# A change to a kernel

A Trainium2 kernel in Tile for eight cores. Each change is traced through the code before it is run; then its result is given, and at the end why.

## The reference

~~~python
import jax, jax.numpy as jnp
from jax import lax
import numpy as np
D_MODEL = 1024
BATCH = 1
SEQ = 512
DEPTH = 1
GLA_HEADS = 4
GLA_QK = D_MODEL // 2
GLA_V = D_MODEL
GLA_DK = GLA_QK // GLA_HEADS
GLA_DV = GLA_V // GLA_HEADS
GLA_LOWRANK = 16
GLA_LOGIT_NORM = 16.0
HGRN_EXPAND = 128
HGRN_HEADS = D_MODEL // HGRN_EXPAND
HGRN_K = D_MODEL
HGRN_V = D_MODEL
HGRN_DV = HGRN_V // HGRN_HEADS
D_FF = ((8 * D_MODEL // 3 + 255) // 256) * 256
CONV_W = 3
CHUNK = 64
EPS = 1e-6
IN_SIZES = (GLA_QK, GLA_QK, GLA_V, GLA_V, GLA_LOWRANK,
            HGRN_K, HGRN_K, HGRN_V, HGRN_V, D_MODEL, D_MODEL)
D_IN = sum(IN_SIZES)
kernel_name = "hybrid_gla_hgrn2_convffn_adaln"
def rmsnorm(x, w):
    x32 = x.astype(jnp.float32)
    return x32 * lax.rsqrt(jnp.mean(x32 * x32, axis=-1, keepdims=True) + EPS) * w.astype(jnp.float32)
def chunk_gated_linear_attn(q, k, v, log_g, scale):
    B, T, H, dk = q.shape
    dv = v.shape[-1]
    N = T // CHUNK
    def blk(t):
        return t.astype(jnp.float32).reshape(B, N, CHUNK, H, t.shape[-1]).transpose(0, 3, 1, 2, 4)
    q, k, v, log_g = blk(q) * scale, blk(k), blk(v), blk(log_g)
    b = jnp.cumsum(log_g, axis=3)
    b_ref = b[..., CHUNK // 2 - 1:CHUNK // 2, :]
    b_last = b[..., -1:, :]
    causal = jnp.tril(jnp.ones((CHUNK, CHUNK), dtype=bool))
    scores = jnp.einsum('bhnik,bhnjk->bhnij', q * jnp.exp(b - b_ref), k * jnp.exp(b_ref - b))
    scores = jnp.where(causal, scores, 0.0)
    o_intra = jnp.einsum('bhnij,bhnjv->bhniv', scores, v)
    chunk_state = jnp.einsum('bhnjk,bhnjv->bhnkv', k * jnp.exp(b_last - b), v)
    chunk_decay = jnp.exp(b_last[..., 0, :])
    def step(S, inp):
        d, u = inp
        return d[..., None] * S + u, S
    _, S_prev = lax.scan(step, jnp.zeros((B, H, dk, dv), jnp.float32),
                         (jnp.moveaxis(chunk_decay, 2, 0), jnp.moveaxis(chunk_state, 2, 0)))
    S_prev = jnp.moveaxis(S_prev, 0, 2)
    o_inter = jnp.einsum('bhnik,bhnkv->bhniv', q * jnp.exp(b), S_prev)
    return (o_intra + o_inter).transpose(0, 2, 3, 1, 4).reshape(B, T, H, dv)
def token_mixer(h, w_in, w_gk2, b_gk2, gla_norm_w, lb, hgrn_norm_w, w_out):
    B, T, _ = h.shape
    proj = h @ w_in
    idx = np.cumsum(np.array(IN_SIZES))[:-1].tolist()
    gq, gk, gv, gg, glr, hq, hf, hi, hg, ma, mb = jnp.split(proj, idx, axis=-1)
    def heads(t, n):
        return t.reshape(B, T, n, t.shape[-1] // n)
    log_alpha = jax.nn.log_sigmoid((glr @ w_gk2 + b_gk2).astype(jnp.float32)) / GLA_LOGIT_NORM
    o_a = chunk_gated_linear_attn(heads(gq, GLA_HEADS), heads(gk, GLA_HEADS), heads(gv, GLA_HEADS),
                                  heads(log_alpha, GLA_HEADS), GLA_DK ** -0.5)
    y_a = (rmsnorm(o_a, gla_norm_w) * jax.nn.silu(heads(gg, GLA_HEADS))).reshape(B, T, GLA_V)
    sf = jax.nn.sigmoid(hf.astype(jnp.float32))
    f = lb + (1.0 - lb) * sf
    key = (1.0 - lb) * jax.nn.sigmoid(-hf.astype(jnp.float32))
    o_b = chunk_gated_linear_attn(heads(jax.nn.silu(hq), HGRN_HEADS), heads(key, HGRN_HEADS),
                                  heads(hi, HGRN_HEADS), heads(jnp.log(f), HGRN_HEADS), HGRN_EXPAND ** -0.5)
    y_b = (rmsnorm(o_b, hgrn_norm_w) * jax.nn.silu(heads(hg, HGRN_HEADS))).reshape(B, T, HGRN_V)
    merged = jax.nn.sigmoid(ma) * y_a + jax.nn.sigmoid(mb) * y_b
    return merged @ w_out
def conv_ffn(h, w_up, conv_w, conv_b, w_down):
    u = h @ w_up
    u = lax.conv_general_dilated(u, conv_w[:, None, :].astype(u.dtype), window_strides=(1,),
                                 padding=[(CONV_W - 1, 0)],
                                 dimension_numbers=('NWC', 'WIO', 'NWC'),
                                 feature_group_count=2 * D_FF) + conv_b
    gate, up = jnp.split(u, 2, axis=-1)
    return (jax.nn.silu(gate) * up) @ w_down
def setup_float32(seed: int = 0) -> dict:
    key = jax.random.key(0)
    ks = jax.random.split(key, 20)
    def nrm(k, shape, scale):
        return jax.random.normal(k, shape, jnp.float32) * scale
    return {
        "x": nrm(ks[0], (BATCH, SEQ, D_MODEL), 1.0),
        "c": nrm(ks[1], (BATCH, D_MODEL), 1.0),
        "w_ada": nrm(ks[2], (DEPTH, D_MODEL, 6 * D_MODEL), 0.5 * D_MODEL ** -0.5),
        "b_ada": nrm(ks[3], (DEPTH, 6 * D_MODEL), 0.02),
        "norm_mix_w": 1.0 + nrm(ks[4], (DEPTH, D_MODEL), 0.02),
        "w_in": nrm(ks[5], (DEPTH, D_MODEL, D_IN), D_MODEL ** -0.5),
        "w_gk2": nrm(ks[6], (DEPTH, GLA_LOWRANK, GLA_QK), GLA_LOWRANK ** -0.5),
        "b_gk2": nrm(ks[7], (DEPTH, GLA_QK), 0.1),
        "gla_norm_w": 1.0 + nrm(ks[8], (DEPTH, GLA_DV), 0.02),
        "hgrn_lb": nrm(ks[9], (DEPTH + 1, HGRN_K), 0.1),
        "hgrn_norm_w": 1.0 + nrm(ks[10], (DEPTH, HGRN_DV), 0.02),
        "w_out": nrm(ks[11], (DEPTH, D_MODEL, D_MODEL), D_MODEL ** -0.5),
        "norm_ffn_w": 1.0 + nrm(ks[12], (DEPTH, D_MODEL), 0.02),
        "w_up": nrm(ks[13], (DEPTH, D_MODEL, 2 * D_FF), D_MODEL ** -0.5),
        "conv_w": nrm(ks[14], (DEPTH, CONV_W, 2 * D_FF), CONV_W ** -0.5),
        "conv_b": nrm(ks[15], (DEPTH, 2 * D_FF), 0.02),
        "w_down": nrm(ks[16], (DEPTH, D_FF, D_MODEL), D_FF ** -0.5),
        "final_norm_w": 1.0 + nrm(ks[17], (D_MODEL,), 0.02),
    }
def reference_float32(x, c, w_ada, b_ada, norm_mix_w, w_in, w_gk2, b_gk2, gla_norm_w, hgrn_lb,
              hgrn_norm_w, w_out, norm_ffn_w, w_up, conv_w, conv_b, w_down, final_norm_w):
    out_dtype = x.dtype
    lb_all = jnp.cumsum(jax.nn.softmax(hgrn_lb.astype(jnp.float32), axis=0), axis=0)
    c_act = jax.nn.silu(c.astype(jnp.float32))
    h_res = x
    for l in range(DEPTH):
        ada = c_act @ w_ada[l] + b_ada[l]
        sh_a, sc_a, g_a, sh_f, sc_f, g_f = [t[:, None, :] for t in jnp.split(ada, 6, axis=-1)]
        h = rmsnorm(h_res, norm_mix_w[l]) * (1.0 + sc_a) + sh_a
        h_res = h_res + g_a * token_mixer(h, w_in[l], w_gk2[l], b_gk2[l], gla_norm_w[l],
                                          lb_all[l], hgrn_norm_w[l], w_out[l])
        h = rmsnorm(h_res, norm_ffn_w[l]) * (1.0 + sc_f) + sh_f
        h_res = h_res + g_f * conv_ffn(h, w_up[l], conv_w[l], conv_b[l], w_down[l])
    return rmsnorm(h_res, final_norm_w).astype(out_dtype)
_drawn_inputs = setup_float32
def setup_float32(seed=0):
    import zlib
    import numpy as np
    out = dict(_drawn_inputs(seed))
    spreads = {}
    factors = {'b_ada': 2.736,
     'norm_mix_w': 8.0,
     'w_gk2': 2.728,
     'b_gk2': 8.0,
     'gla_norm_w': 27.145,
     'hgrn_lb': 8.0,
     'hgrn_norm_w': 22.985,
     'norm_ffn_w': 22.748,
     'conv_b': 21.99,
     'final_norm_w': 8.503}
    for name, (base, spread) in spreads.items():
        noise = np.random.default_rng([zlib.crc32(name.encode()), seed]).standard_normal(out[name].shape)
        drawn = base * np.exp(spread * noise) if base else spread * noise
        out[name] = __import__('jax').numpy.asarray(drawn.astype(out[name].dtype))
    for name, factor in factors.items():
        out[name] = (out[name] * factor).astype(out[name].dtype)
    return out
def setup_inputs():
    return {k: jnp.asarray(v).astype(jnp.bfloat16) for k, v in setup_float32(0).items()}
def reference(**inputs):
    out = reference_float32(**{k: v.astype(jnp.float32) for k, v in inputs.items()})
    return jax.tree.map(lambda v: v.astype(jnp.bfloat16), out)
~~~

## The kernel

This version passes the check below. Parts that the changes do not touch are left out, as marked.

~~~python
import numpy as np
import ml_dtypes
from concourse import mybir
import concourse.bass as bass
from concourse.alu_op_type import AluOpType as OP
BF = mybir.dt.bfloat16
F32 = mybir.dt.float32
ACT = mybir.ActivationFunctionType
AX = mybir.AxisListType
R8 = ("core_a", "core_b", "hbm")
R4 = ("core_a", "core_b")
EPS = 1e-6
OFF = dict(gq=0, gk=512, gv=1024, gg=2048, glr=3072, hq=3088, hf=4112, hi=5136, hg=6160, ma=7184, mb=8208)
def input_shard_spec():
    return {
# ... lines 16 to 18 left out
        "b_gk2": (None, R4),
        "gla_norm_w": (None, "hbm"),
        "hgrn_lb": (None, R8),
    }
def kernel(tc, ins, outs):
    nc = tc.nc
    v, s, g, te = nc.vector, nc.scalar, nc.gpsimd, nc.tensor
# ... lines 26 to 36 left out
    with tc.sbuf_pool(name="sb", bufs=1) as sb, tc.sbuf_pool(name="wk", bufs=1) as wk, \
            tc.psum_pool(name="ps", bufs=1) as ps, tc.manual_schedule(engines={mybir.EngineType.Activation, mybir.EngineType.SP}):
        def pj(name, shape=(128, 512), dt=F32):
            return ps.tile(list(shape), dt, name=name, tag="pj", bufs=3)
        def la(name, shape=(128, 512), dt=F32):
            return ps.tile(list(shape), dt, name=name, tag="la", bufs=2)
        def tl(name, shape, dt=F32, **kw):
            return sb.tile(list(shape), dt, name=name, **kw)
        def wt(name, shape, dt=F32, **kw):
            return wk.tile(list(shape), dt, name=name, **kw)
# ... lines 47 to 53 left out
        rowsA = tl("rowsA", (56, 128), BF)
        rowsB = tl("rowsB", (19, 128), BF)
        gt0 = tl("gt0", (1, 8))
        gt1 = tl("gt1", (1, 8))
        vec = tl("vec", (128, 80))
        cvr = tl("cvr", (8, 352), BF)
        cvv = tl("cvv", (128, 3, 8))
        ident = tl("ident", (128, 128), BF)
        mask = tl("mask", (128, 4, 64), mybir.dt.int16)
        rst = tl("rst", (128, 512))
        sel = tl("sel", (128, 8))
        wrow = tl("wrow", (128, 256), BF)
        one1024 = tl("one1024", (128, 128), BF)
        epsc = tl("epsc", (128, 1))
        wglr = tl("wglr", (128, 8, 32), BF)
        wgk0 = tl("wgk0", (16, 128), BF)
        wgs = tl("wgs", (128, 128), BF)
        whh = tl("whh", (128, 8, 2, 128), BF)
        wqk = tl("wqk", (128, 8, 2, 128), BF)
        wv = tl("wv", (128, 8, 2, 128), BF)
        wg = tl("wg", (128, 8, 4, 128), BF)
        wout = tl("wout", (128, 8, 1024), BF)
        wup = tl("wup", (128, 8, 2, 352), BF)
        adap = tl("adap", (128, 48))
        adag0 = tl("adag0", (128, 8, 16))
        adag1 = tl("adag1", (128, 8, 32))
        ada = tl("ada", (128, 48))
        ss = [tl(f"ss{h}", (128, 2, 2)) for h in range(NH)]
        ssg = [tl(f"ssg{h}", (128, 8, 2)) for h in range(NH)]
        merged = [tl(f"merged{h}", (128, 8, 32), BF) for h in range(NH)]
        mg = [tl(f"mg{h}", (128, 8, 32), BF) for h in range(NH)]
        h2 = [tl(f"h2{h}", (128, 8, 32), BF) for h in range(NH)]
        H2 = [tl(f"H2{h}", (128, 8, 8, 32), BF) for h in range(NH)]
        hres = tl("hres", (128, 8, 2, 32))
        act = [[tl(f"act{h}{j}", (128, TN), BF) for j in range(3)] for h in range(NH)]
        pd = [[tl(f"pd{h}{q}", (128, 8, 4, 32), BF) for q in range(2)] for h in range(NH)]
        rv = [[tl(f"rv{h}{q}", (128, 8, 4, 32), BF) for q in range(2)] for h in range(NH)]
        fin = [tl(f"fin{h}", (128, 256), BF) for h in range(NH)]
        allf = [tl(f"allf{h}", (128, 8, 256), BF) for h in range(NH)]
        fmod = tl("fmod", (128, 8))
        shared = [adag0, adag1] + ssg + mg + H2 + rv[0] + rv[1] + allf
        with tc.collective(replica_groups=[list(range(8))], shared_outs=[t[:] for t in shared], sems=len(shared)) as cc:
            semi = iter(cc.sems)
            def xchg(dst, src, **kw):
# ... lines 98 to 109 stand in the diff
                    v.tensor_scalar(t[:], t[:], c2, c3, op0=OP.add, op1=OP.mult)
                    v.tensor_tensor(y, y, t[:], op=OP.mult)
            D = nc.sync.dma_start
            GD = nc.gpsimd.dma_start
            gate_i = [0]
            def gate(dep):
                i = gate_i[0]
                gate_i[0] += 1
                D(out=gt1[0:1, i:i + 1], in_=dep)
            D(out=c_sb[:], in_=ins["c"].rearrange("o p -> p o"))
            D(out=wada[:, 0:2048], in_=ins["w_ada"][0, :, 0:2048])
            D(out=rowsA[0:48, :], in_=ins["b_ada"][0].rearrange("(k p) -> k p", p=128))
            D(out=rowsA[48:56, :], in_=ins["norm_mix_w"][0].rearrange("(k p) -> k p", p=128))
            xr = ins["x"][0].rearrange("(a p) d -> p a d", p=128)
            for a in range(4):
                D(out=x_sb[:, a, :], in_=xr[:, a, :])
            W = ins["w_in"][0].rearrange("(k p) c -> p k c", p=128)
            GD(out=ident[:], in_=ident_d[:])
# ... lines 128 to 137 stand in the diff
            v.memset(epsc[:], EPS)
            v.memset(wgs[:], 0.0)
            def warm(dep, n):
                pw = ps.tile([128, 512], F32, name="pw", tag="u", bufs=1)
                for _ in range(n):
                    te.matmul(pw[:], zz[:, 0:128], dep, start=True, stop=True)
            s.activation(c_act[:], c_sb[:], ACT.Silu)
            s.preload_act_table_set("natural_log_exp_and_others")
            rs = tl("rs", (128, 2, 4))
            lnx = tl("lnx", (128, 4))
            rstd = tl("rstd", (128, 4))
            pa = la("pa", (128, 16))
            for i in range(16):
                te.matmul(pa[:, i:i + 1], wada[:, i * 128:i * 128 + 128], c_act[:], start=True, stop=True)
            v.tensor_copy(adap[:, 0:16], pa[:])
            sm0 = next(semi)
            n0 = cc.remote_dma_broadcast_einops(adag0[:], adap[:, 0:16], remote_sem=sm0, repeat="R p f -> S p R f")
# ... lines 155 to 162 stand in the diff
                v.scalar_tensor_tensor(junk[:, 512:1024], x_sb[:, a, 512:1024], 1.0, x_sb[:, a, 512:1024], op0=OP.mult, op1=OP.mult,
                                       accum_out=rs[:, 1, a:a + 1])
                warm(x_sb[:, a, 0:512], 2)
            v.tensor_tensor(rs[:, 0, :], rs[:, 0, :], rs[:, 1, :], op=OP.add)
# ... lines 167 to 172 stand in the diff
            pv = la("pv", (128, 80), BF)
            te.transpose(pv[:, 0:56], rowsA[:], ident[0:56, 0:56])
            v.tensor_copy(vec[:, 0:56], pv[:, 0:56])
            v.tensor_reduce(ada[:, 0:16], adag0[:].rearrange("p r f -> p f r"), axis=AX.X, op=OP.add)
            v.tensor_tensor(ada[:, 0:16], ada[:, 0:16], vec[:, 0:16], op=OP.add)
            amod = tl("amod", (128, 8))
            v.scalar_tensor_tensor(amod[:], ada[:, 8:16], 1.0, vec[:, 48:56], op0=OP.add, op1=OP.mult)
            for k in range(8):
                pt = ps.tile([128, 512], F32, name="pt", tag=("pj", "o")[k % 2], bufs=(3, 2)[k % 2])
                for a in range(4):
                    te.matmul(pt[:, a * 128:a * 128 + 128], x_sb[:, a, k * 128:k * 128 + 128], dg[:, a, :], start=True, stop=True)
                if k % 2 == 0:
                    v.tensor_scalar(hT[:, k, :], pt[:], amod[:, k:k + 1], ada[:, k:k + 1], op0=OP.mult, op1=OP.add)
                else:
                    s.activation(hT[:, k, :], pt[:], ACT.Identity, bias=ada[:, k:k + 1], scale=amod[:, k:k + 1])
            pvb = la("pvb", (128, 20), BF)
            te.transpose(pvb[:, 0:19], rowsB[:], ident[0:19, 0:19])
            v.tensor_copy(vec[:, 72:75], pvb[:, 0:3])
            v.tensor_copy(vec[:, 56:72], pvb[:, 3:19])
            lbt = tl("lbt", (128, 6))
            v.tensor_tensor(lbt[:, 0:1], vec[:, 73:74], vec[:, 74:75], op=OP.subtract)
            s.activation(lbt[:, 1:2], lbt[:, 0:1], ACT.Tanh, scale=0.5)
            v.tensor_scalar(lbt[:, 2:3], lbt[:, 1:2], -0.25, 0.25, op0=OP.mult, op1=OP.add)
            v.tensor_scalar(lbt[:, 3:4], lbt[:, 1:2], 0.25, 0.75, op0=OP.mult, op1=OP.add)
            v.tensor_scalar(lbt[:, 4:5], lbt[:, 1:2], 0.25, -0.25, op0=OP.mult, op1=OP.add)
            bgk = tl("bgk", (128, 1))
            v.tensor_scalar(bgk[:], vec[:, 72:73], 1.0 / 16, None, op0=OP.mult)
            for j in range(4):
                v.tensor_scalar(wgs[32 * j:32 * j + 16, :], wgk0[:], 1.0 / 16, None, op0=OP.mult)
            head = (pid // 2) * 128
            own = pid * 128
            cof = pid * 352
            def wl(dst, n, off):
# ... lines 206 to 211 stand in the diff
            wl(wqk[:, :, 1, :], "gk", head)
            for i, n in enumerate(("gg", "hg", "ma", "mb")):
                wl(wg[:, :, i, :], n, own)
            D(out=mask[:].rearrange("p a c -> p (a c)"), in_=mask_d[:])
            D(out=sel[:], in_=sel_d[bass.ds(pid, 1), :].broadcast_to([128, 8]))
            D(out=wrow[:, 0:128], in_=ins["gla_norm_w"][:, :].broadcast_to([128, 128]))
            D(out=wrow[:, 128:256], in_=ins["hgrn_norm_w"][:, :].broadcast_to([128, 128]))
            for a in range(2):
                D(out=wada[:, 2048 + a * 2048:4096 + a * 2048], in_=ins["w_ada"][0, :, 2048 + a * 2048:4096 + a * 2048])
            wdn = tl("wdn", (128, 4, 1024), BF, tag="xw")
            D(out=cvr[0:6, :], in_=ins["conv_w"][0].rearrange("s (g c) -> (s g) c", g=2)[:, bass.ds(cof, 352)])
            D(out=cvr[6:8, :], in_=ins["conv_b"][0].rearrange("(g c) -> g c", g=2)[:, bass.ds(cof, 352)])
            for h in range(NH):
                D(out=xo[h * 32:h * 32 + 32, :], in_=ins["x"][0, bass.ds(pid * 32 + h * 256, 32), :])
            wor = ins["w_out"][0].rearrange("(k p) d -> p k d", p=128)
            for k in range(0, 8, 2):
                D(out=wout[:, k:k + 2, :], in_=wor[:, k:k + 2, :])
            wur = ins["w_up"][0].rearrange("(k p) (g c) -> p k g c", p=128, g=2)
            for k in range(0, 8, 2):
                for gi in range(2):
# ... lines 232 to 238 stand in the diff
            phf = pj("phf")
            proj(phf[:], whh[:, :, 1, :])
            pg = la("pg")
            for k in range(8):
                jj = k % 4
                te.matmul(pg[32 * jj:32 * jj + 32, :], wglr[:, k, :], hT[:, k, :], start=k < 4, stop=k >= 4, tile_position=(0, 32 * jj))
            glr = wt("glr", (128, 512), BF)
            v.tensor_copy(glr[:], pg[:])
            phq = pj("phq")
            proj(phq[:], whh[:, :, 0, :])
            pk = la("pk")
            te.matmul(pk[:], wgs[:], glr[:], start=True, stop=True)
            th = wt("th", (128, 512))
            qs = wt("qs", (128, 512), BF)
            s.activation(th[:], phf[:], ACT.Tanh, scale=0.5)
# ... lines 254 to 259 stand in the diff
            LG = wt("LG", (128, 2, 512))
            b = wt("b", (128, 2, 512))
            s.activation(LG[:, 1, :], th[:], ACT.Ln, bias=lbt[:, 3:4], scale=lbt[:, 2:3])
# ... lines 263 to 270 stand in the diff
                for a in range(2):
                    t0 = (a2 * 2 + a) * 128
                    for k in range(8):
                        te.matmul(pvv[:, a, :], hT[:, k, t0:t0 + 128], wv[:, k].rearrange("p g c -> p (g c)"), start=k == 0, stop=k == 7)
                s.activation(vv[:, a2 * 2:a2 * 2 + 2, :], pvv[:], ACT.Copy)
            pgq = ps.tile([128, 512], F32, name="pgq", tag="o", bufs=2)
# ... lines 277 to 284 stand in the diff
            kkf = wt("kkf", (128, 2, 512), BF)
# ... lines 286 to 297 stand in the diff
                bd = wt("bd", (128, 16, 32), bufs=2)
                v.tensor_tensor(bd[:], b4, b4[:, :, 15:16].broadcast_to([128, 16, 32]), op=OP.subtract)
                sm = wt("sm", (128, 48), bufs=2)
                g.tensor_copy(sm[:, 0:16], b4[:, :, 15])
                g.tensor_tensor(sm[:, 16:32].rearrange("p (n u) -> p n u", u=2),
# ... lines 303 to 324 stand in the diff
            def attn(h):
                oT = ps.tile([128, 2, 2, 128], F32, name="oT", tag="o", bufs=2)
                pkt = la("pkt", (128, 2, 2, 128), BF)
                for hd in (1, 0):
                    for a in range(2):
                        te.transpose(pkt[:, hd, a, :], kd[:, hd, h * 256 + a * 128:h * 256 + a * 128 + 128], ident[:])
                v.tensor_copy(kdT[:, :, 2 * h:2 * h + 2, :], pkt[:])
                psc = la("psc", (128, 2, 2, 64))
                for hd in (1, 0):
                    for c in range(4):
                        q0, gc = 64 * (c % 2), h * 4 + c
                        te.matmul(psc[q0:q0 + 64, hd, c // 2, 0:32], KK[:, hd, gc, 0:64], qq[:, hd, gc * 64:gc * 64 + 32], start=True, stop=True)
                        te.matmul(psc[q0:q0 + 64, hd, c // 2, 32:64], KK[:, hd, gc, 64:128], qq[:, hd, gc * 64 + 32:gc * 64 + 64], start=True, stop=True)
                sch = scm[:, h * 4:h * 4 + 4, :]
                for q0 in (0, 64):
                    v.copy_predicated(sch[q0:q0 + 64, :, q0:q0 + 64], mask[q0:q0 + 64], psc[q0:q0 + 64].rearrange("p a b c -> p (a b) c"))
                U = [ps.tile([128, 4, 128], F32, name="U", tag="u", bufs=1), la("U1", (128, 4, 128))]
                for hd in (1, 0):
                    for c in range(4):
                        q0, ga = 64 * (c % 2), h * 2 + c // 2
                        te.matmul(U[c % 2][:, hd * 2 + c // 2, :], kdT[q0:q0 + 64, hd, ga, :], vv[q0:q0 + 64, ga, hd * 128:hd * 128 + 128], start=True, stop=True)
                for c in range(4):
                    for hd in (1, 0):
                        q0, gc, a = 64 * (c % 2), h * 4 + c, c // 2
                        prev = S.get((hd, gc))
                        dst = oT[q0:q0 + 64, a, hd, :]
                        te.matmul(dst, sch[:, hd * 2 + a, q0:q0 + 64], vv[:, h * 2 + a, hd * 128:hd * 128 + 128], start=True, stop=prev is None)
                        if prev is not None:
                            te.matmul(dst, qe[:, hd, gc * 64:gc * 64 + 64], prev[:], start=False, stop=True)
                        if gc < 7:
                            nx = tl(f"S{hd}{gc + 1}", (128, 128), BF)
                            u_ = U[c % 2][:, hd * 2 + a, :]
                            if prev is None:
                                v.tensor_copy(nx[:], u_)
                            else:
                                v.scalar_tensor_tensor(nx[:], prev[:], ex[:, hd, 40 + gc:41 + gc], u_, op0=OP.mult, op1=OP.add)
                            S[(hd, gc + 1)] = nx
                return oT
            def gates(h):
                for a in (2 * h, 2 * h + 1):
                    pgt = pj("pgt")
                    for k in range(8):
                        te.matmul(pgt[:], hT[:, k, a * 128:a * 128 + 128], wg[:, k].rearrange("p g c -> p (g c)"), start=k == 0, stop=k == 7)
                    sg = wt("sg", (128, 256), BF, bufs=2)
                    tm = wt("tm", (128, 256), BF, bufs=2)
                    s.activation(sg[:], pgt[:, 0:256], ACT.Silu)
# ... lines 371 to 382 stand in the diff
                v.tensor_tensor(s8[:], ssg[h][:], sel[:].unsqueeze(2).broadcast_to([128, 8, 2]), op=OP.mult)
# ... lines 384 to 390 stand in the diff
                    m2 = wt("m2", (128, 128), BF, bufs=2)
                    v.scalar_tensor_tensor(m2[:], oT[:, a, 1, :], rr[:, 1, a:a + 1], G[:, h * 2 + a, 128:256], op0=OP.mult, op1=OP.mult)
                    v.scalar_tensor_tensor(m1[:], oT[:, a, 0, :], rr[:, 0, a:a + 1], G[:, h * 2 + a, 0:128], op0=OP.mult, op1=OP.mult)
                    v.tensor_tensor(m1[:], m1[:], m2[:], op=OP.add)
                    te.transpose(pm[:, a, :], m1[:], ident[:])
                v.tensor_copy(merged[h][:].rearrange("p r t -> p (r t)"), pm[:].rearrange("p a t -> p (a t)"))
# ... lines 397 to 408 stand in the diff
                px = la("px", (128, 8, 64), BF)
                for k in range(8):
                    te.transpose(px[:, k, :], xo[:, k * 128:k * 128 + 128], ident[0:64, 0:64])
                v.tensor_copy(xoT[:], px[:])
                pc = la("pc", (128, 3, 8), BF)
                for j, m in JM:
                    te.transpose(pc[0:m, j, :], cvr[:, j * 128:j * 128 + m], ident[0:8, 0:8])
                    v.tensor_copy(cvv[0:m, j, :], pc[0:m, j, :])
            def post(h):
                py = la("py", (128, 8, 32))
                for j in range(8):
                    for r in range(8):
                        te.matmul(py[:, j, :], wout[:, r, j * 128:j * 128 + 128], mg[h][:, r, :], start=r == 0, stop=r == 7)
                hr = hres[:, :, h, :]
                tmp = wt("tmp", (128, 8, 32), tag="y", bufs=2)
                v.tensor_tensor(tmp[:], py[:], bc8(ada[:, 16:24], 32), op=OP.mult)
                v.tensor_tensor(hr, tmp[:], xoT[:, :, h * 32:h * 32 + 32], op=OP.add)
                sq2 = wt("sq2", (128, 8, 32), BF, tag="sq3", bufs=2)
                s.activation(sq2[:], hr, ACT.Square)
                pq = la("pq", (128, 32))
                for j in range(8):
                    te.matmul(pq[:], one1024[:], sq2[:, j, :], start=j == 0, stop=j == 7)
                hA = wt("hA", (128, 8, 32), bufs=2)
                v.tensor_tensor(hA[:], hr, bc8(fmod[:], 32), op=OP.mult)
                l2 = wt("l2", (128, 32), bufs=2)
                r2 = wt("r2", (128, 32), bufs=2)
                v.tensor_scalar(l2[:], pq[:], EPS, None, op0=OP.add)
                rsqrt(r2[:], l2[:], (128, 32), "p")
                v.tensor_tensor(hA[:], hA[:], r2[:].unsqueeze(1).broadcast_to([128, 8, 32]), op=OP.mult)
                v.tensor_tensor(h2[h][:], hA[:], bc8(ada[:, 24:32], 32), op=OP.add)
                xchg(H2[h][:].rearrange("p r k t -> p r (k t)"), h2[h][:].rearrange("p k t -> p (k t)"), repeat="R p f -> S p R f")
            ub = {}
            def ffn(h, j):
                m = JM[j][1]
                pu = pj("pu", (128, 2, TN))
                for gi in range(2):
                    for k in range(8):
                        te.matmul(pu[0:m, gi, :], wup[:, k, gi, j * 128:j * 128 + m], H2[h][:, :, k, :], start=k == 0, stop=k == 7)
                u = tl(f"ub{h}{j}", (128, 2, TN + 2), BF)
                ub[(h, j)] = u
                if h == 0:
                    g.memset(u[0:m, :, 0:2], 0.0)
                else:
                    g.tensor_copy(u[0:m, :, 0:2], ub[(h - 1, j)][0:m, :, TN:TN + 2])
                s.activation(u[0:m, :, 2:TN + 2], pu[0:m], ACT.Copy)
                cas = []
                for gi in range(2):
                    w = [cvv[0:m, j, si * 2 + gi:si * 2 + gi + 1] for si in range(4)]
                    ca = wt("ca", (128, TN), BF, bufs=4)
                    s.activation(ca[0:m], pu[0:m, gi, :], ACT.Identity, bias=w[3], scale=w[2])
                    cas.append(ca)
                for gi in range(2):
                    w = [cvv[0:m, j, si * 2 + gi:si * 2 + gi + 1] for si in range(4)]
                    ca = cas[gi]
                    v.scalar_tensor_tensor(ca[0:m], u[0:m, gi, 1:TN + 1], w[1], ca[0:m], op0=OP.mult, op1=OP.add)
                    v.scalar_tensor_tensor(ca[0:m], u[0:m, gi, 0:TN], w[0], ca[0:m], op0=OP.mult, op1=OP.add)
                return cas
            def ffn_act(h, j, cas):
                m = JM[j][1]
                sl = wt("sl", (128, TN), BF, bufs=2)
                s.activation(sl[0:m], cas[0][0:m], ACT.Silu)
                v.tensor_tensor(act[h][j][0:m, :], sl[0:m], cas[1][0:m], op=OP.mult)
            pps = {}
            def down_mm(h, js):
                if (h, 0) not in pps:
                    for q, (tg, nb) in enumerate((("o", 2), ("o", 2), ("u", 1), ("pj", 3))):
                        pps[(h, q)] = ps.tile([128, 2, TN], F32, name="pp", tag=tg, bufs=nb)
                for j in js:
                    m = JM[j][1]
                    for q in range(4):
                        for i in range(2):
                            jd = q * 2 + i
                            te.matmul(pps[(h, q)][:, i, :], wdn[0:m, j, jd * 128:jd * 128 + 128], act[h][j][0:m, :],
                                      start=j == 0 and i == 0, stop=j == 2 and i == 1)
            def down_x(h):
                for q in range(4):
                    dst = pd[h][q // 2][:, :, (q % 2) * 2:(q % 2) * 2 + 2, :]
                    src = pps[(h, q)][:].rearrange("p i (r t) -> p r i t", r=8)
                    if q % 2:
                        v.tensor_copy(dst, src)
                    else:
                        s.activation(dst, src, ACT.Copy)
                    if q % 2:
                        xchg(rv[h][q // 2][:].rearrange("p r i t -> p r (i t)"), pd[h][q // 2][:].rearrange("p r i t -> p r (i t)"),
                             rearrange="R p S f -> S p R f")
            def final(h):
                py = la("pdn", (128, 8, 32))
                for q in range(2):
                    for r in range(8):
                        te.matmul(py[:, 4 * q:4 * q + 4, :], ident[:], rv[h][q][:, r, :, :], start=r == 0, stop=r == 7)
                y = wt("y", (128, 8, 32), bufs=2)
                sq3 = wt("sq3", (128, 8, 32), BF, bufs=2)
                hv = hres[:, :, h, :]
                for q in range(2):
                    sl_ = slice(4 * q, 4 * q + 4)
                    v.tensor_tensor(y[:, sl_], py[:, sl_], ada[:, 40 + 4 * q:44 + 4 * q].unsqueeze(2).broadcast_to([128, 4, 32]), op=OP.mult)
                    v.tensor_tensor(y[:, sl_], y[:, sl_], hv[:, sl_], op=OP.add)
                    s.activation(sq3[:, sl_], y[:, sl_], ACT.Square)
                pq = la("pq3", (128, 32))
                for j in range(8):
                    te.matmul(pq[:], one1024[:], sq3[:, j, :], start=j == 0, stop=j == 7)
                v.tensor_tensor(y[:], y[:], bc8(vec[:, 64:72], 32), op=OP.mult)
                l3 = wt("l2", (128, 32), bufs=2)
                r3 = wt("r2", (128, 32), bufs=2)
                v.tensor_scalar(l3[:], pq[:], EPS, None, op0=OP.add)
                rsqrt(r3[:], l3[:], (128, 32), "p")
                yb = wt("yb", (128, 8, 32), BF, bufs=2)
                v.tensor_tensor(yb[:], y[:], r3[:].unsqueeze(1).broadcast_to([128, 8, 32]), op=OP.mult)
                pf = la("pf", (128, 2, 128))
                for i in range(2):
                    for q in range(4):
                        te.matmul(pf[32 * q:32 * q + 32, i, :], yb[:, q * 2 + i, :], ident[:], start=True, stop=True, tile_position=(0, 32 * q))
                v.tensor_copy(fin[h][:], pf[:].rearrange("p i d -> p (i d)"))
# ... lines 522 to 531 stand in the diff
            post(0)
            post(1)
            c00 = ffn(0, 0)
            c01 = ffn(0, 1)
            ffn_act(0, 0, c00)
            c02 = ffn(0, 2)
            ffn_act(0, 1, c01)
            ffn_act(0, 2, c02)
            c10 = ffn(1, 0)
            down_mm(0, (0, 1, 2))
            ffn_act(1, 0, c10)
            down_x(0)
# ... lines 544 to 552 stand in the diff
~~~

## The check

Each version is built for the chip and then run in the instruction-level simulator with its race detector on. The run must end, and the outputs must be finite and agree with the reference within bounds. A version can fail by a data race, a semaphore race, a deadlock, NaN or inf, wrong values, a read of memory that it has not written, or a refusal by the build. The simulator fills memory that was never written with NaN and refuses most reads of bytes that still belong to an earlier tile. Tile gives a tile its slot at its first write; tiles of one tag take their slots in the order in which the code first writes them, while other ready work may be reordered; a deadlock over slots is found when the kernel is built.

## Change 1, to the kernel above

~~~diff
--- before.py
+++ after.py
@@ -98,12 +98,12 @@
                 sm = next(semi)
                 n = cc.remote_dma_broadcast_einops(dst, src, remote_sem=sm, **kw)
                 cc.wait_inc(sm, n, acquire=[dst])
-            def rsqrt(dst, x, shape, tag):
+            def rsqrt(dst, x, shape, tag, gain=1.0):
                 y = dst
                 t = wt("nt" + tag, shape, bufs=2)
                 I32 = mybir.dt.int32
                 v.tensor_scalar(y.bitcast(I32), x.bitcast(I32), -0.5, float(0x5F3759DF), op0=OP.mult, op1=OP.add)
-                for c1, c2, c3 in ((-10.0 / 3, 5.0, 0.375),):
+                for c1, c2, c3 in ((-10.0 / 3, 5.0, 0.375 * gain),):
                     v.tensor_tensor(t[:], y, y, op=OP.mult)
                     v.scalar_tensor_tensor(t[:], t[:], 1.0, x, op0=OP.mult, op1=OP.mult)
                     v.scalar_tensor_tensor(t[:], t[:], c1, t[:], op0=OP.add, op1=OP.mult)
@@ -128,10 +128,8 @@
             g.memset(wglr[:], 0.0)
             GD(out=wglr[:, :, 0:16], in_=W[:, :, OFF["glr"]:OFF["glr"] + 16])
             GD(out=wgk0[:], in_=ins["w_gk2"][0])
-            GD(out=rowsB[0:1, :], in_=ins["b_gk2"][:, :])
-            GD(out=rowsB[1:3, :], in_=ins["hgrn_lb"][:, :])
-            GD(out=rowsB[3:11, :], in_=ins["norm_ffn_w"][0].rearrange("(k p) -> k p", p=128))
-            GD(out=rowsB[11:19, :], in_=ins["final_norm_w"].rearrange("(k p) -> k p", p=128))
+            region = tc.manual_schedule(engines={mybir.EngineType.DVE, mybir.EngineType.Pool})
+            region.__enter__()
             zz = tl("zz", (128, 512), BF)
             v.memset(zz[:], 0.0)
             v.memset(one1024[:], 1.0 / 1024)
@@ -155,8 +153,6 @@
             g.tensor_copy(gt0[0:1, 0:1], adap[0:1, 0:1])
             gate(gt0[0:1, 0:1])
             cc.wait_inc(sm0, n0, acquire=[adag0[:]])
-            g.memset(rst[:], 1.0)
-            g.memset(rst[:].rearrange("p (n u) -> p n u", u=64)[:, :, 0], 0.0)
             for a in range(4):
                 junk = wt("junk", (128, 1024), BF, tag="bd", bufs=2)
                 s.activation(junk[:, 0:512], x_sb[:, a, 0:512], ACT.Square, accum_out=rs[:, 0, a:a + 1])
@@ -167,6 +163,12 @@
             s.activation(lnx[:], rs[:, 0, :], ACT.Ln, bias=epsc[:], scale=1.0 / 1024)
             s.activation(rstd[:], lnx[:], ACT.Exp, scale=-0.5)
             s.preload_act_table_set("silu_and_others")
+            g.memset(rst[:], 1.0)
+            g.memset(rst[:].rearrange("p (n u) -> p n u", u=64)[:, :, 0], 0.0)
+            KK = wt("KK", (128, 2, 8, 128), BF)
+            scm = wt("scm", (128, 8, 128), BF)
+            g.memset(KK[:, :, :, 32:64], 0.0)
+            g.memset(scm[:], 0.0)
             dg = tl("dg", (128, 4, 128), BF)
             for a in range(4):
                 v.tensor_scalar(dg[:, a, :], ident[:], rstd[:, a:a + 1], None, op0=OP.mult)
@@ -206,6 +208,10 @@
                 D(out=dst, in_=W[:, :, bass.ds(OFF[n] + off, 128)])
             wl(whh[:, :, 1, :], "hf", own)
             wl(whh[:, :, 0, :], "hq", own)
+            D(out=rowsB[0:1, :], in_=ins["b_gk2"][:, :])
+            D(out=rowsB[1:3, :], in_=ins["hgrn_lb"][:, :])
+            D(out=rowsB[3:11, :], in_=ins["norm_ffn_w"][0].rearrange("(k p) -> k p", p=128))
+            D(out=rowsB[11:19, :], in_=ins["final_norm_w"].rearrange("(k p) -> k p", p=128))
             wl(wv[:, :, 0, :], "gv", own)
             wl(wv[:, :, 1, :], "hi", own)
             wl(wqk[:, :, 0, :], "gq", head)
@@ -232,7 +238,6 @@
                     D(out=wup[:, k:k + 2, gi, :], in_=wur[:, k:k + 2, gi, bass.ds(cof, 352)])
             D(out=wdn[:, 0:2, :], in_=ins["w_down"][0, bass.ds(cof, 256), :].rearrange("(j p) d -> p j d", p=128))
             D(out=wdn[0:96, 2, :], in_=ins["w_down"][0, bass.ds(cof + 256, 96), :])
-            v.tensor_scalar(wrow[:], wrow[:], 0.5, None, op0=OP.mult)
             def proj(dst, w):
                 for k in range(8):
                     te.matmul(dst, w[:, k, :], hT[:, k, :], start=k == 0, stop=k == 7)
@@ -254,6 +259,8 @@
             ab = wt("ab", (128, 512))
             mn = wt("mn", (128, 512))
             s.activation(ab[:], pk[:], ACT.Abs, bias=bgk[:])
+            key = wt("key", (128, 512), BF)
+            v.tensor_scalar(key[:], th[:], lbt[:, 4:5], lbt[:, 2:3], op0=OP.mult, op1=OP.add)
             v.tensor_scalar(mn[:], pk[:], bgk[:], 0.0, op0=OP.add, op1=OP.min)
             s.activation(qs[:], phq[:], ACT.Silu)
             s.preload_act_table_set("natural_log_exp_and_others")
@@ -263,8 +270,6 @@
             v.tensor_tensor_scan(b[:, 1, :], rst[:], LG[:, 1, :], 0.0, op0=OP.mult, op1=OP.add)
             s.activation(ab[:], ab[:], ACT.Exp, scale=-16.0)
             s.activation(ab[:], ab[:], ACT.Ln, bias=1.0)
-            v.scalar_tensor_tensor(LG[:, 0, :], ab[:], -1.0 / 16, mn[:], op0=OP.mult, op1=OP.add)
-            v.tensor_tensor_scan(b[:, 0, :], rst[:], LG[:, 0, :], 0.0, op0=OP.mult, op1=OP.add)
             vv = wt("vv", (128, 4, 256), BF)
             for a2 in range(2):
                 pvv = pj("pvv", (128, 2, 256))
@@ -277,8 +282,6 @@
             proj(pgq[:], wqk[:, :, 0, :])
             pgk = ps.tile([128, 512], F32, name="pgk", tag="o", bufs=2)
             proj(pgk[:], wqk[:, :, 1, :])
-            key = wt("key", (128, 512), BF)
-            v.tensor_scalar(key[:], th[:], lbt[:, 4:5], lbt[:, 2:3], op0=OP.mult, op1=OP.add)
             e1 = wt("e1", (128, 2, 512), BF)
             e2 = wt("e2", (128, 2, 512), BF)
             qq = wt("qq", (128, 2, 512), BF)
@@ -286,12 +289,8 @@
             qe = wt("qe", (128, 2, 512), BF)
             kd = wt("kd", (128, 2, 512), BF)
             ex = wt("ex", (128, 2, 48))
-            KK = wt("KK", (128, 2, 8, 128), BF)
-            scm = wt("scm", (128, 8, 128), BF)
-            g.memset(KK[:, :, :, 32:64], 0.0)
-            g.memset(scm[:], 0.0)
             sc_ = 128.0 ** -0.5
-            for hd in (1, 0):
+            def decay(hd):
                 bh = b[:, hd, :]
                 b4 = bh.rearrange("p (n u) -> p n u", u=32)
                 bc = bh.rearrange("p (n u) -> p n u", u=64)
@@ -303,22 +302,30 @@
                                 bc[:, :, 63:64].broadcast_to([128, 8, 2]), bc[:, :, 15:48:32], op=OP.subtract)
                 g.tensor_tensor(sm[:, 32:40], bc[:, :, 47], bc[:, :, 15], op=OP.subtract)
                 g.tensor_copy(sm[:, 40:48], bc[:, :, 63])
+                bdf = bd[:].rearrange("p n u -> p (n u)")
+                s.activation(e2[:, hd, :], bdf, ACT.Exp, scale=-1.0)
+                s.activation(e1[:, hd, :], bdf, ACT.Exp)
+                s.activation(ex[:, hd, :], sm[:], ACT.Exp)
+            def scaled(hd):
                 e1h, e2h = e1[:, hd, :], e2[:, hd, :]
-                bdf = bd[:].rearrange("p n u -> p (n u)")
-                s.activation(e1h, bdf, ACT.Exp)
-                s.activation(e2h, bdf, ACT.Exp, scale=-1.0)
-                s.activation(ex[:, hd, :], sm[:], ACT.Exp)
-                v.scalar_tensor_tensor(qq[:, hd, :], (qs if hd else pgq)[:], sc_, e1h, op0=OP.mult, op1=OP.mult)
                 v.tensor_tensor(kkf[:, hd, :], (key if hd else pgk)[:], e2h, op=OP.mult)
                 kk4 = kkf[:, hd, :].rearrange("p (n u) -> p n u", u=64)
                 g.tensor_copy(KK[:, hd, :, 0:32], kk4[:, :, 0:32])
                 g.tensor_copy(KK[:, hd, :, 96:128], kk4[:, :, 32:64])
+                v.scalar_tensor_tensor(qq[:, hd, :], (qs if hd else pgq)[:], sc_, e1h, op0=OP.mult, op1=OP.mult)
                 v.tensor_tensor(KK[:, hd, :, 64:96], kk4[:, :, 0:32], ex[:, hd, 32:40].unsqueeze(2).broadcast_to([128, 8, 32]), op=OP.mult)
                 v.tensor_tensor(kd[:, hd, :].rearrange("p (n u) -> p n u", u=32), kkf[:, hd, :].rearrange("p (n u) -> p n u", u=32),
                                 ex[:, hd, 16:32].unsqueeze(2).broadcast_to([128, 16, 32]), op=OP.mult)
                 v.tensor_tensor(qe[:, hd, :].rearrange("p (n u) -> p n u", u=32), qq[:, hd, :].rearrange("p (n u) -> p n u", u=32),
                                 ex[:, hd, 0:16].unsqueeze(2).broadcast_to([128, 16, 32]), op=OP.mult)
+            decay(1)
+            v.scalar_tensor_tensor(LG[:, 0, :], ab[:], -1.0 / 16, mn[:], op0=OP.mult, op1=OP.add)
+            v.tensor_tensor_scan(b[:, 0, :], rst[:], LG[:, 0, :], 0.0, op0=OP.mult, op1=OP.add)
+            decay(0)
             s.preload_act_table_set("silu_and_others")
+            scaled(1)
+            scaled(0)
+            region.__exit__(None, None, None)
             S = {}
             kdT = wt("kdT", (128, 2, 4, 128), BF)
             G = wt("G", (128, 4, 256), BF)
@@ -371,12 +378,13 @@
                     s.activation(tm[:], pgt[:, 256:512], ACT.Tanh, scale=0.5)
                     g.tensor_tensor(sg[:], sg[:], wrow[:], op=OP.mult)
                     v.scalar_tensor_tensor(G[:, a, :], tm[:], 1.0, sg[:], op0=OP.add, op1=OP.mult)
-            def merge(h, oT):
+            def stats(h, oT):
                 for hd in (0, 1):
                     for a in range(2):
                         jq = wt("jq", (128, 128), BF, bufs=2)
                         s.activation(jq[:], oT[:, a, hd, :], ACT.Square, accum_out=ss[h][:, hd, a:a + 1])
                 xchg(ssg[h][:], ss[h][:, 0, :], repeat="R p f -> S p R f")
+            def merge(h, oT):
                 sx = wt("sx", (128, 2, 2), bufs=2)
                 s8 = wt("s8", (128, 8, 2), bufs=2)
                 rr = wt("rr", (128, 2, 2), bufs=2)
@@ -384,7 +392,7 @@
                 v.tensor_reduce(sx[:, 0, :], s8[:].rearrange("p r f -> p f r"), axis=AX.X, op=OP.add)
                 v.tensor_scalar(sx[:, 0, :], sx[:, 0, :], EPS, None, op0=OP.add)
                 v.tensor_scalar(sx[:, 1, :], ss[h][:, 1, :], 1.0 / 128, EPS, op0=OP.mult, op1=OP.add)
-                rsqrt(rr[:].rearrange("p h a -> p (h a)"), sx[:].rearrange("p h a -> p (h a)"), (128, 4), "m")
+                rsqrt(rr[:].rearrange("p h a -> p (h a)"), sx[:].rearrange("p h a -> p (h a)"), (128, 4), "m", gain=0.5)
                 pm = la("pm", (128, 2, 128), BF)
                 for a in range(2):
                     m1 = wt("m1", (128, 128), BF, bufs=2)
@@ -397,12 +405,13 @@
                 xchg(mg[h][:], merged[h][:], rearrange="R p S t -> S p R t")
             def bc8(ap, n):
                 return ap.unsqueeze(2).broadcast_to([128, 8, n])
-            def ada2():
+            def ada2_send():
                 pb = la("pb", (128, 32))
                 for i in range(32):
                     te.matmul(pb[:, i:i + 1], wada[:, 2048 + i * 128:2048 + i * 128 + 128], c_act[:], start=True, stop=True)
                 v.tensor_copy(adap[:, 16:48], pb[:])
                 xchg(adag1[:], adap[:, 16:48], repeat="R p f -> S p R f")
+            def ada2():
                 v.tensor_reduce(ada[:, 16:48], adag1[:].rearrange("p r f -> p f r"), axis=AX.X, op=OP.add)
                 v.tensor_tensor(ada[:, 16:48], ada[:, 16:48], vec[:, 16:48], op=OP.add)
                 v.scalar_tensor_tensor(fmod[:], ada[:, 32:40], 1.0, vec[:, 56:64], op0=OP.add, op1=OP.mult)
@@ -522,10 +531,13 @@
                 xchg(allf[h][:], fin[h][:], repeat="R p f -> S p R f")
                 for q in range(4):
                     D(out=out[0, h * 256:h * 256 + 256, q * 256:q * 256 + 256].rearrange("(r t) d -> t r d", r=8), in_=allf[h][32 * q:32 * q + 32, :, :])
+            ada2_send()
             o0 = attn(0)
+            gates(0)
+            stats(0, o0)
             o1 = attn(1)
-            gates(0)
             gates(1)
+            stats(1, o1)
             ada2()
             merge(0, o0)
             merge(1, o1)
@@ -544,9 +556,8 @@
             c11 = ffn(1, 1)
             c12 = ffn(1, 2)
             ffn_act(1, 1, c11)
+            ffn_act(1, 2, c12)
+            down_mm(1, (0, 1, 2))
+            down_x(1)
             final(0)
-            down_mm(1, (0, 1))
-            ffn_act(1, 2, c12)
-            down_mm(1, (2,))
-            down_x(1)
             final(1)
~~~

### Trace

1. Hunks in the diff's order.
 a. `rsqrt` gains `gain=1.0`, which multiplies c3 (0.375).
 b. Four `GD(out=rowsB[...])` loads go from their old place. A manual-order region for DVE and Pool opens there.
 c. The two `g.memset(rst...)` leave their old place.
 d. They reappear after the rstd `Exp`, joined by the allocations and memsets of KK and scm.
 e. The four rowsB loads reappear as `D(...)` on the SP queue, after `wl(whh[:, :, 0, :], "hq", own)`.
 f. `v.tensor_scalar(wrow[:], wrow[:], 0.5...)` goes.
 g. `key` moves up, before `mn`.
 h. LG[:, 0] and its scan leave; the old `key` and KK/scm lines go.
 i. The hd loop splits into `decay` and `scaled`, with LG[:, 0] and its scan between `decay(1)` and `decay(0)`. The region closes after `scaled(0)`.
 j. `merge` splits into `stats` and `merge`; `gain=0.5` goes to the "m" rsqrt; `ada2` splits into `ada2_send` and `ada2`.
 k. The order of attn, gates, stats, final and down_mm at the tail changes.

2. Hunk a. The loop ends with `t = (t + c2) * c3` and then `y = y * t`. Making c3 0.5 times as large halves y exactly once, since the tuple has one entry. The other callers ("p") use the default 1.0. The operands stay immediates on DVE.

3. Hunks f and j, the factor. Before, wrow carried 0.5 into `sg * wrow`, hence into G for both column halves. Now G is doubled, and rr holds four values (hd 0 and 1, a 0 and 1), all halved. m1 and m2 each use one rr and one G, so the product is unchanged. The 0.5 is the sigmoid's half from `tanh + 1`. The algebra agrees.

4. Hunks b and e, rowsB. Question: who writes rowsB before its first read? The readers are `te.transpose(pvb[:, 0:19], rowsB[:], ident[0:19, 0:19])` and, through PSUM, `v.tensor_copy(vec[:, 72:75], pvb[:, 0:3])` and `v.tensor_copy(vec[:, 56:72], pvb[:, 3:19])`. They stand after the hT loop and before `lbt = tl(...)`. The new writes stand after `def wl(dst, n, off):`, which follows lbt, bgk, wgs and `head = (pid // 2) * 128`.
 Line numbers confirm it: the hunk at 167 starts at new line 163, an offset of -4, and adds 6, giving +2; the next hunk is 206 to 208, also +2. So no line between was moved, and the transpose remains ahead of the four loads.

5. Question: could another write fill rowsB first? `rowsB = tl("rowsB", (19, 128), BF)` only allocates. The earlier D loads write rowsA[0:48] and rowsA[48:56], not rowsB. The omitted lines 26 to 36 and 47 to 53 stand before the tile is created. Lines 155 to 162 and 206 to 211 stand in the diff, where no write of rowsB precedes the transpose. The omitted stretches inside the collective stand in the diff too, so their content is the diff's plus context. No writer remains.

6. Question: could the scheduler place the loads before the transpose anyway? Dependencies are traced from access history in code order. A read of rowsB followed by a write is a write-after-read, so the four DMAs are made to wait for the transpose; they cannot supply its data. In the manual SP order the loads also sit after the whh loads. The TensorE read therefore has no producer at all. All 19 partitions by 128 bf16 values are bytes that nothing wrote, with NaN in them, or a tile with no slot when the transpose is scheduled, since the slot comes with the first write.
 Following the value: vec[:, 72:75] would give bgk and lbt, and vec[:, 56:72] the two norm weights, so every output depends on it. The read itself is met first.

7. Hunks c and d. rst is first read by `v.tensor_tensor_scan(b[:, 1, :], rst[:], ...)`, well after its memsets. KK's memset writes columns 32:64 only; `scaled` fills 0:32, 96:128 (Pool) and 64:96 (DVE) before attn reads them. scm is zeroed whole before `copy_predicated`. These have their writers.

8. Hunk g. `key` reads th and lbt[:, 4:5], lbt[:, 2:3]; th's Tanh is issued on ScalarE before, lbt before that. The writers exist in form, though lbt carries step 6's data.

9. Hunks h and i, engine order. DVE in code order: key, mn, scan of b1, bd for hd 1, LG0, scan of b0, bd for hd 0, then `scaled`. ScalarE in code order: Abs, Silu, Ln of LG1, Exp and Ln of ab, the vv copies, Exps of decay(1), then of decay(0). bd1 needs b1 only; LG0 needs ab and mn; Exps of decay(0) need bd0. Each edge goes from an earlier item to a later one, so no cycle appears. bd has 2 slots for two uses; sm likewise. Pool's sm writes use b4 from the scan, then its KK copies follow kkf; Pool touches only SBUF there.

10. Hunk j. `stats(h)` writes ss[h] by accumulator and sends column block 0; `merge(h)` reads ss[h][:, 1] and ssg[h] later. The order of `next(semi)` is the same code on every core. `ada2_send` uses `la` and ends its need of the bank with the copy to adap, before attn's own `la` tiles. `ada2` still precedes `post(0)`, where ada[:, 16:24] is read.

11. Hunk k. `down_mm(1, (0, 1, 2))` needs act[1][0..2]. `ffn_act(1, 2, c12)` now precedes it; that of j=0 and j=1 also. It takes two "o" slots, "u" and one "pj"; down_x(0)'s copies of pps[(0, q)] come earlier in code, so those slots are released. `final(0)` uses `la` only and follows; its rv[0] arrives by an exchange sent before.

12. Weighing. The one fault is certain on every schedule: the transpose of rowsB precedes every write of rowsB in the code, and the tracker orders the writes after it. The forecast is a read of memory never written. Should the builder object to a tile read before it has a slot, the same fault would show as a build refusal or a stuck allocation; the printed lines do not settle that, and NaN on the way is a later sign of the same read.

Verdict before the run: it reads memory that it has not written, or goes out of bounds (chance of passing: 4 in 100).

### Result

The version produced NaN or inf.

~~~text
concourse.bass_interp.WorkerFailure: Worker process crashed during simulation: 1 (exit code 1), 7 (exit code 1)
Worker 1 raised bass_rust.NonfiniteError: pvb_316 has 384 nan elements, 100%
(The other workers' errors are in this exception's `raised`, and on stderr.)
~~~

## Trying a fix

Step 4 found it, and step 6 confirms that nothing supplies the data. The 384 NaN elements, 100%, in `pvb_316` are 128 x 3, the `pvb[:, 0:3]` read by the first copy. The loads must precede `te.transpose(pvb[:, 0:19], ...)`, still on SP after `whh`.

~~~diff
--- before.py
+++ after.py
@@ -188,4 +188,15 @@
                 else:
                     s.activation(hT[:, k, :], pt[:], ACT.Identity, bias=ada[:, k:k + 1], scale=amod[:, k:k + 1])
+            head = (pid // 2) * 128
+            own = pid * 128
+            cof = pid * 352
+            def wl(dst, n, off):
+                D(out=dst, in_=W[:, :, bass.ds(OFF[n] + off, 128)])
+            wl(whh[:, :, 1, :], "hf", own)
+            wl(whh[:, :, 0, :], "hq", own)
+            D(out=rowsB[0:1, :], in_=ins["b_gk2"][:, :])
+            D(out=rowsB[1:3, :], in_=ins["hgrn_lb"][:, :])
+            D(out=rowsB[3:11, :], in_=ins["norm_ffn_w"][0].rearrange("(k p) -> k p", p=128))
+            D(out=rowsB[11:19, :], in_=ins["final_norm_w"].rearrange("(k p) -> k p", p=128))
             pvb = la("pvb", (128, 20), BF)
             te.transpose(pvb[:, 0:19], rowsB[:], ident[0:19, 0:19])
@@ -202,15 +213,4 @@
             for j in range(4):
                 v.tensor_scalar(wgs[32 * j:32 * j + 16, :], wgk0[:], 1.0 / 16, None, op0=OP.mult)
-            head = (pid // 2) * 128
-            own = pid * 128
-            cof = pid * 352
-            def wl(dst, n, off):
-                D(out=dst, in_=W[:, :, bass.ds(OFF[n] + off, 128)])
-            wl(whh[:, :, 1, :], "hf", own)
-            wl(whh[:, :, 0, :], "hq", own)
-            D(out=rowsB[0:1, :], in_=ins["b_gk2"][:, :])
-            D(out=rowsB[1:3, :], in_=ins["hgrn_lb"][:, :])
-            D(out=rowsB[3:11, :], in_=ins["norm_ffn_w"][0].rearrange("(k p) -> k p", p=128))
-            D(out=rowsB[11:19, :], in_=ins["final_norm_w"].rearrange("(k p) -> k p", p=128))
             wl(wv[:, :, 0, :], "gv", own)
             wl(wv[:, :, 1, :], "hi", own)
~~~

The four loads fill all 19 rows before the transpose in code, so Tile makes it wait for them. The moved stretch issues only SP DMAs, and no other SP DMA stood between the two places, so the order on SP, ScalarE, DVE and Pool stays that of change 1. No tile or byte is added. The remaining risk is a fault in the regrouped regions or tail that the NaN hid; the steps on slots and the halved gain hold, so it weighs little. Chance of passing: 88 in 100.

The patched version passed the check.

The run confirms that the patched version passes; it was not run on a chip. The patch cures the fault and keeps the loads on SP after `whh`, so no part of the change is given up. Moving the transpose and its dependents below the loads would also mend it. The forecast's "the steps on slots ... hold" is false of step 9: `junk` shares the two "bd" slots. No other hunk was tested alone.

## Why change 1 failed

The rule that decides the case comes from the code order and Tile's dependency tracking: a read that stands before its producer gets no wait on it. In the passing kernel the `GD` loads stood ahead of the transpose in the code, so it waited for them.

A chip would be harmed (not run): it would transpose whatever bytes lie in `rowsB`, so what that run loads of `b_gk2`, `hgrn_lb`, `norm_ffn_w` and `final_norm_w` never reaches `vec`.

The trace in hindsight. The forecast named the right fault, but the verdict's class, a read of memory that it has not written, did not come: the run is classed as NaN or inf. Steps 4 and 5 decided the cause: the offsets recount correctly, and no other printed line writes `rowsB` before the transpose.

Step 6 is false in "The read itself is met first": the message shows no refusal of `rowsB`; it names NaN in the transpose's output.

Step 12 left open a build refusal or a stuck allocation; the result settles that the program was built and ran. Step 9 is false in "bd has 2 slots for two uses": the four `junk` tiles carry `tag="bd"` too, so the two slots serve six tiles. No fault follows, since the `junk` tiles are written earlier in the code and never read. The closures in steps 7 to 11 agree otherwise with the patched version passing, which keeps those hunks.

To carry over. When loads of a buffer are moved later or to another queue, find every reader that needs the loaded data in code order and check that it still stands after the new load; the tracker turns a load after its reader into a write-after-read and supplies no data.
